# A change to a kernel

A Trainium2 kernel in raw Bass. Each change is traced through the code before it is run; then its result is given, and at the end why.

## The inputs

From the reference program:

~~~python
D_MODEL = 2048
BATCH = 1
SEQ = 512
DEPTH = 1
HEAD_DIM = 128
MIX_WIDTH = D_MODEL
N_RET_HEADS = MIX_WIDTH // HEAD_DIM // 2
N_DIFF_HEADS = MIX_WIDTH // HEAD_DIM // 2
RET_DK = HEAD_DIM
RET_DV = HEAD_DIM
RET_WIDTH = N_RET_HEADS * RET_DV
DIFF_DQK = HEAD_DIM // 2
DIFF_DV = HEAD_DIM
DIFF_WIDTH = N_DIFF_HEADS * DIFF_DV
D_FF = 4 * D_MODEL
RET_CHUNK = 128
Q_BLOCK = 128
ROPE_THETA = 500000.0
RET_THETA = 10000.0
DIFF_ROT_DIM = DIFF_DQK // 4
NORM_EPS = 1e-6
GN_EPS = 1e-5
IN_SPLITS = (RET_WIDTH, RET_WIDTH, RET_WIDTH, RET_WIDTH,
             N_DIFF_HEADS * 2 * DIFF_DQK, N_DIFF_HEADS * 2 * DIFF_DQK, DIFF_WIDTH)
IN_WIDTH = sum(IN_SPLITS)
kernel_name = "hybrid_retention_diffattn_block"
_drawn_inputs = setup_inputs
def setup_inputs(seed: int = 0) -> dict:
    key = jax.random.key(seed)
    ks = jax.random.split(key, 18)
    f32 = jnp.float32
    x = jax.random.normal(ks[0], (BATCH, SEQ, D_MODEL), f32)
    c = jax.random.normal(ks[1], (BATCH, D_MODEL), f32)
    w_ada = jax.random.normal(ks[2], (DEPTH, D_MODEL, 6 * D_MODEL), f32) * (0.5 * D_MODEL ** -0.5)
    b_ada = jax.random.normal(ks[3], (DEPTH, 6 * D_MODEL), f32) * 0.02
    norm1_w = 1.0 + 0.05 * jax.random.normal(ks[4], (DEPTH, D_MODEL), f32)
    norm2_w = 1.0 + 0.05 * jax.random.normal(ks[5], (DEPTH, D_MODEL), f32)
    w_in = jax.random.normal(ks[6], (DEPTH, D_MODEL, IN_WIDTH), f32) * D_MODEL ** -0.5
    ret_gn_w = 1.0 + 0.05 * jax.random.normal(ks[7], (DEPTH, RET_WIDTH), f32)
    diff_lq1 = 0.1 * jax.random.normal(ks[8], (DEPTH, DIFF_DQK), f32)
    diff_lk1 = 0.1 * jax.random.normal(ks[9], (DEPTH, DIFF_DQK), f32)
    diff_lq2 = 0.1 * jax.random.normal(ks[10], (DEPTH, DIFF_DQK), f32)
    diff_lk2 = 0.1 * jax.random.normal(ks[11], (DEPTH, DIFF_DQK), f32)
    diff_subln_w = 1.0 + 0.05 * jax.random.normal(ks[12], (DEPTH, DIFF_WIDTH), f32)
    w_out = jax.random.normal(ks[13], (DEPTH, MIX_WIDTH, D_MODEL), f32) * MIX_WIDTH ** -0.5
    w_mlp1 = jax.random.normal(ks[14], (DEPTH, D_MODEL, D_FF), f32) * D_MODEL ** -0.5
    w_mlp2 = jax.random.normal(ks[15], (DEPTH, D_FF, D_MODEL), f32) * D_FF ** -0.5
    final_norm_w = 1.0 + 0.05 * jax.random.normal(ks[16], (D_MODEL,), f32)
    return {"x": x, "c": c, "w_ada": w_ada, "b_ada": b_ada, "norm1_w": norm1_w,
            "norm2_w": norm2_w, "w_in": w_in, "ret_gn_w": ret_gn_w,
            "diff_lq1": diff_lq1, "diff_lk1": diff_lk1, "diff_lq2": diff_lq2,
            "diff_lk2": diff_lk2, "diff_subln_w": diff_subln_w, "w_out": w_out,
            "w_mlp1": w_mlp1, "w_mlp2": w_mlp2, "final_norm_w": final_norm_w}
def setup_inputs(seed=0):
    import zlib
    import numpy as np
    out = dict(_drawn_inputs(seed))
    spreads = {}
    factors = {'norm1_w': 3.733,
     'ret_gn_w': 8.0,
     'diff_lq1': 5.977,
     'diff_lk1': 64.0,
     'diff_lq2': 64.0,
     'diff_subln_w': 32.2,
     'norm2_w': 8.0,
     'diff_lk2': 8.0}
    for name, (base, spread) in spreads.items():
        noise = np.random.default_rng([zlib.crc32(name.encode()), seed]).standard_normal(out[name].shape)
        drawn = base * np.exp(spread * noise) if base else spread * noise
        out[name] = __import__('jax').numpy.asarray(drawn.astype(out[name].dtype))
    for name, factor in factors.items():
        out[name] = (out[name] * factor).astype(out[name].dtype)
    return out
~~~

## The kernel

This version passes the check below. Parts that the changes do not touch are left out, as marked.

~~~python
from contextlib import ExitStack
import numpy as np
import concourse.bass as bass
from concourse import mybir
F32 = mybir.dt.float32
F32R = mybir.dt.float32r
BF16 = mybir.dt.bfloat16
ALU = mybir.AluOpType
ACT = mybir.ActivationFunctionType
AX_X = mybir.AxisListType.X
P128 = 128
D = 2048
TOK = 512
# ... lines 14 to 20 left out
HALF = D // 2
# ... lines 22 to 31 left out
BLOCKS = 8
CHUNK = BLOCKS * P128
NRAW = 4
# ... lines 35 to 37 left out
MLP_GROUPS = FF // P128 // BLOCKS
# ... lines 39 to 65 left out
def ada_phase(h):
    if not isinstance(h, int):
# ... lines 68 to 82 left out
STRIP = [0, 512, 896, 1152]
STRIPS = 1280
ROWS = [0, 128, 384, 768]
V_B1, V_B, V_N1, V_N2, V_FIN, V_HEAD = 0, 32, 96, 112, 128, 144
N_VEC = 160
FORMS = (1, 2, 6, 5, 7, 3, 4)
MADE_FORMS = (5, 6, 3, 7, 1, 2, 4)
N_FORMS = len(FORMS)
FOLDED = MLP_GROUPS - 1
UNITS = 2 * FOLDED
STEPS = 2 * N_FORMS
N_STEPS = STEPS * UNITS
C_UP_END = C_MLP + 2 * BLOCKS * MLP_GROUPS
LAST_STAGES = ((("form", 5),), (("form", 6),), (("form", 3),), (("form", 7), ("piece", 0)), (("form", 1),),
               (("form", 2), ("piece", 1)), (("form", 4),), (("piece", 2),), (("piece", 3),))
STAGED_LAST = [stage for tile in LAST_STAGES for stage in tile]
LAST0 = N_FORMS * (FOLDED - 1)
N_STAGED = LAST0 + len(STAGED_LAST)
PAIR_OF = ((0, 1), (2, 2), (0, 1), (3, 3), (0, 1), (3, 3), (0, 1))
# ... lines 102 to 110 stand in the diff
def form_stage(g, form):
    if isinstance(g, int) and g == FOLDED - 1:
        return LAST0 + STAGED_LAST.index(("form", form))
    return N_FORMS * g + MADE_FORMS.index(form)
def piece_stage(q):
    return LAST0 + STAGED_LAST.index(("piece", q))
def down_row(g, m):
    return PER_GROUP * g + (C_MLP + 2 * BLOCKS + m)
def last_stages(tt):
    before = sum(len(stages) for stages in LAST_STAGES[:tt])
    return [(LAST0 + before + i, (LAST0 + before + i) % 2, kind, form) for i, (kind, form) in enumerate(LAST_STAGES[tt])]
def landed_after(r):
    s = next(Count(C_UP_END + j) for j in range(NRAW) if Count(C_UP_END + j).place(NRAW) == r)
    return 16 * s.value(NRAW, 1)
def wd_slot(n):
    return (2, 3, 1, 0)[n % 4]
class Count:
    def __init__(self, base, *terms):
        self.base, self.terms = base, terms
    def __add__(self, n):
        return Count(self.base + n, *self.terms)
    def value(self, per=1, add=0):
        total = self.base // per + add
# ... lines 134 to 148 left out
def made(s):
    if s.above(FIRST):
        return s.value(1, 1 - len(WHOLE))
    return SPLIT.index(s.base) + 1
def w_place(s):
    return (s + (KT - len(WHOLE))).place(NW) if s.above(FIRST) else SPLIT.index(s.base) % NW
def w_before(s):
# ... lines 156 to 158 left out
    i = chunks.index(s.base) - NW
    return chunks[i] + 1 if i >= 0 else None
def block_kernel(nc, x_t, c, ada, weights, vecs, lams, rot, decay, ident_in, mask_in, out):
    with ExitStack() as ctx:
        def sb(name, shape, dt=F32):
            return ctx.enter_context(nc.sbuf_tensor(name, shape, dt))
        def sem(name):
            return ctx.enter_context(nc.semaphore(name))
# ... lines 167 to 169 left out
        raw = sb("raw", [P128, NRAW, CHUNK])
        w_hi = sb("w_hi", [P128, NW, CHUNK], F32R)
        w_lo = sb("w_lo", [P128, NW, CHUNK], F32R)
# ... lines 173 to 202 left out
        pair, row = [P128, 2, TOK], [P128, TOK]
        sq, sq_head, ve = in_turn([("sq", pair, F32)], [("sq_head", row, F32), ("ve", row, F32)])
        hf, o_sb, sq_hi = in_turn([("hf", pair, F32)], [("o_sb", row, F32), ("sq_hi", row, F32R)])
        rot_a, rot_b = sb("rot_a", row), sb("rot_b", row)
        ones = rot_a[:, 0:P128]
        ssq, rs0 = in_turn([("ssq", row, F32)], [("rs0", row, F32)])
        r_all, rs1 = in_turn([("r_all", row, F32)], [("rs1", row, F32)])
        sq_lo = sb("sq_lo", row, F32R)
# ... lines 211 to 254 left out
        A_RAW, A_ACT_HI, A_ACT_LO, A_XY, A_SQ, A_ROT, A_TOP, KIB = 17408, 50176, 82944, 115712, 150528, 158720, 168960, 1024
# ... lines 256 to 260 left out
        quarters = [at("quarter_a1", [P128, 4, BLOCKS, P128], A_XY), at("quarter_a2", [P128, 4, BLOCKS, P128], A_RAW),
                    at("quarter_b1", [P128, 4, BLOCKS, P128], A_TOP + 16 * KIB),
                    at("quarter_b2", [P128, 4, BLOCKS, P128], A_TOP + 32 * KIB)]
        both = at("both", [P128, 4, 4, P128], A_TOP + 48 * KIB)
        wd_hi2 = at("wd_hi2", [P128, 2, CHUNK], A_TOP, F32R)
        wd_lo2 = at("wd_lo2", [P128, 2, CHUNK], A_TOP + 8 * KIB, F32R)
# ... lines 267 to 277 left out
        staged_kept = nc.dram_tensor("staged_kept", (N_STAGED, P128, 2048), F32, kind="Internal").ap()
# ... lines 279 to 285 left out
        def form_weights(j, form, kp):
            first, second = quarters[2 * j], quarters[2 * j + 1]
            low, high = slice(2 * kp, 2 * kp + 2), slice(4 + 2 * kp, 6 + 2 * kp)
            return {1: first[:, :, low], 2: first[:, :, high], 6: first[:, :, low], 5: both[:, :, low],
                    7: second[:, :, low], 3: second[:, :, high], 4: first[:, :, high]}[form]
# ... lines 291 to 298 left out
        raw_landed = [sem(f"raw_landed{i}") for i in range(NRAW)]
# ... lines 300 to 323 left out
        newton, half_ready, turned = sem("newton"), sem("half_ready"), sem("turned")
        first_ln, first_exp, first_newton = sem("first_ln"), sem("first_exp"), sem("first_newton")
        rotated_hi, rotated = sem("rotated_hi"), sem("rotated")
        wide_read = sem("wide_read")
        sq_lo_ready = sem("sq_lo_ready")
        y_part_ready, y_dif_ready, root_gated = sem("y_part_ready"), sem("y_dif_ready"), sem("root_gated")
        top_ready, ntop_ready, prob_ready = sem("top_ready"), sem("ntop_ready"), sem("prob_ready")
        top2_ready, ntop2_ready, prob2_ready = sem("top2_ready"), sem("ntop2_ready"), sem("prob2_ready")
        rtotal_ready, r_first_ready = sem("rtotal_ready"), sem("r_first_ready")
        second_ready, diff_ready, diff_turned = sem("second_ready"), sem("diff_ready"), sem("diff_turned")
        bank_free = [sem(f"bank_free{i}") for i in range(4)]
        relu_ready, usq_ready = sem("relu_ready"), sem("usq_ready")
        tile_half_done, x_last_ready = sem("tile_half_done"), sem("x_last_ready")
        hf_half_ready, act_hi_half_ready, act_half_ready = sem("hf_half_ready"), sem("act_hi_half_ready"), sem("act_half_ready")
        x_saved = sem("x_saved")
        sum_made, part_hi_ready, part_ready = sem("sum_made"), sem("part_hi_ready"), sem("part_ready")
        part_saved = [sem(f"part_saved{i}") for i in range(2)]
        quarter_landed = [sem(f"quarter_landed{i}") for i in range(4)]
        form_landed = [sem(f"form_landed{i}") for i in range(N_FORMS)]
# ... lines 343 to 348 stand in the diff
        last_gated, last_whole, y_meant, y_weighted = sem("last_gated"), sem("last_whole"), sem("y_meant"), sem("y_weighted")
        scaled_v, scaled_s = sem("scaled_v"), sem("scaled_s")
        out_written = sem("out_written")
        block = ctx.enter_context(nc.Block())
        @block.sync
        def _(sp):
            def load_raw(s):
                r = s.place(NRAW)
                before = s + -NRAW
                if not s.terms and before.base in WHOLE:
                    sp.wait_ge(chunk_done, before.base + 1)
                elif s.above(NRAW):
                    sp.wait_ge(lo_ready, made(before))
                sp.dma_start(raw[:, r], weights[s.value()]).then_inc(raw_landed[r], 16)
            def load_ada(a):
                r = ada_place(a)[0]
                ring = NADA if a.above(A_RET) else NADA_1
                if a.above(ring):
                    sp.wait_ge(dot_done, a.value(1, 1 - ring))
# ... lines 368 to 376 left out
            def load_phase(h, s0, slots):
                part = 0
                for j in range(len(slots)):
# ... lines 380 to 383 left out
                    if j == 2 and (not isinstance(h, int) or h < NRET):
# ... lines 385 to 388 left out
            for k in range(KT):
                for a in (2 * k, 2 * k + 1):
                    if a in HALF_ROWS:
                        load_ada_halves(HALF_ROWS.index(a))
# ... lines 393 to 404 left out
            with sp.Fori(EARLY + 1, NRET) as h:
# ... lines 406 to 410 left out
            with sp.Fori(0, 10) as i:
# ... lines 412 to 423 left out
            def load_up(s, row):
                r = s.place(NRAW)
                sp.wait_ge(lo_ready, made(s + -NRAW))
                sp.dma_start(raw[:, r], weights[row]).then_inc(raw_landed[r], 16)
            def load_quarter(q, row):
                sp.dma_start(quarters[q][:].rearrange("p m k c -> p m (k c)"),
                             weights[bass.ds(row, 4)].rearrange("m p c -> p m c")).then_inc(quarter_landed[q], 16)
            def load_form(pos, stage):
                sp.dma_start(form_sb[pos][:].rearrange("p k e t -> p (k e t)").bitcast(F32), staged_kept[stage])\
                    .then_inc(form_landed[pos], 16)
            def load_piece(q):
                sp.dma_start(piece_sb[q][:].rearrange("p k e t -> p (k e t)").bitcast(F32), staged_kept[piece_stage(q)])\
                    .then_inc(piece_landed[q], 16)
            def load_x_piece(i):
                part, d = i // 4, i % 4
                if i >= 2:
                    sp.wait_ge(x_turned, i - 1)
                sp.dma_start(x_piece[:, i % 2], x_kept[4 * d:4 * d + 4, :, half_tokens(part)].rearrange("k p t -> p k t"))\
                    .then_inc(x_piece_landed[i % 2], 16)
            def next_unit(v, q, row1, row2):
                sp.wait_ge(dlo_ready, STEPS * v - 2)
# ... lines 445 to 454 stand in the diff
                for j in range(16):
                    load_up(Count(C_MLP + j, (16, g)), PER_GROUP * g + (C_MLP + j))
            sp.wait_ge(x_saved, 16)
            load_quarter(0, down_row(0, 0))
            sp.wait_ge(part_saved[0], 16 * 4)
            sp.wait_ge(part_saved[1], 16 * 3)
            for pos in range(3):
# ... lines 462 to 467 stand in the diff
                sp.wait_ge(lo_ready, made(s + -NRAW))
                sp.dma_start(quarters[1][:, r].rearrange("p k c -> p (k c)"), weights[down_row(0, 8 + r)])\
                    .then_inc(raw_landed[r], 16)
            sp.wait_ge(chunk_done, C_UP_END)
            for pos in range(3, N_FORMS):
                load_form(pos, form_stage(0, FORMS[pos]))
            for i in range(2):
# ... lines 475 to 488 stand in the diff
            for q in range(4):
                sp.wait_ge(d_done, STEPS * (UNITS - 1) + 2 * q + 2)
                load_piece(q)
            sp.wait_ge(d_done, STEPS * (UNITS - 1) + 10)
            load_x_piece(0)
            load_x_piece(1)
            sp.wait_ge(dlo_ready, N_STEPS)
            for i in (2, 3):
                load_quarter(i, down_row(FOLDED, 4 * i))
            for i in range(4, 8):
                sp.wait_ge(dlo_ready, N_STEPS + 4 * (i - 3))
                load_quarter(i % 4, down_row(FOLDED, 4 * (i % 4)))
                load_x_piece(i - 2)
            load_x_piece(6)
            load_x_piece(7)
            def store(tb, cols, scaled, count):
                sp.wait_ge(scaled, count)
                sp.dma_start(out[tb * P128:(tb + 1) * P128, cols], y_acc[:, tb, cols]).then_inc(out_written, 16)
# ... lines 507 to 518 left out
        def _(pe):
# ... lines 520 to 539 left out
            def first_chunk(k):
# ... lines 541 to 549 left out
                pe.wait_ge(act_ready, SPLIT.index(k) + 1)
# ... lines 551 to 578 left out
            def whole_chunk(k):
                pe.wait_ge(raw_landed[k % NRAW], 16 * (k // NRAW + 1))
                pe.wait_ge(h_ready, WHOLE.index(k) + 1)
                for i in range(BLOCKS):
                    mm = pe.matmul(bank[i][:], raw[:, k % NRAW, i * P128:(i + 1) * P128], xy[:, k],
# ... lines 584 to 658 left out
            def ret_scores(hp):
                pe.wait_ge(q_ready, hp + 1)
                pe.wait_ge(k_ready, hp + 1)
                if not isinstance(hp, int) or hp > 0:
# ... lines 663 to 716 left out
            def first_tile_chunk(s, half):
                def low_half(k):
                    return (act_ready, len(SPLIT) + RESTS.index(k) + 1) if k in WHOLE else None
# ... lines 720 to 722 left out
            def project(h, s0, slots, stage):
                head1 = isinstance(h, int) and h == 1
                for j in range(slots):
                    at = j - 1 if head1 else j
                    late = stage is ret_stage and (at == 0 or at == 4 and not head1)
                    if at in stage and not late:
                        stage[at](h - 1)
# ... lines 730 to 735 left out
                    if late:
                        if head1 and at == 0:
                            pe.wait_ge(gate_ready, 1 + EARLY)
                        stage[at](h - 1)
# ... lines 740 to 752 left out
            with pe.Fori(EARLY + 1, NRET) as h:
# ... lines 754 to 756 left out
            with pe.Fori(0, 3) as i:
# ... lines 758 to 786 left out
            def form_chunk(v, j, pos, kp):
                i = 2 * pos + kp
                n, place = STEPS * v + i, STEPS * j + i
                pair = PAIR_OF[pos][j]
                pe.wait_ge(dhi_ready, n + 1)
                high, low = wd(True, place), wd(False, place)
                for kk in range(2):
                    cols = slice(kk * TOK, (kk + 1) * TOK)
                    for t in range(2):
                        tokens = slice(t * P128, (t + 1) * P128)
                        start = pos in STARTS and kp == 0 and kk == 0
                        pe.matmul(bank[2 * pair + t][:], form_sb[pos][:, 2 * kp + kk, 0, tokens], high[:, cols],
                                  start=start, stop=False, skip_group_check=True)
                        pe.matmul(bank[2 * pair + t][:], form_sb[pos][:, 2 * kp + kk, 1, tokens], high[:, cols],
                                  start=False, stop=False, skip_group_check=True)
                pe.wait_ge(dlo_ready, n + 1)
                for kk in range(2):
                    cols = slice(kk * TOK, (kk + 1) * TOK)
                    for t in range(2):
                        tokens = slice(t * P128, (t + 1) * P128)
                        mm = pe.matmul(bank[2 * pair + t][:], form_sb[pos][:, 2 * kp + kk, 0, tokens], low[:, cols],
                                       start=False, stop=kp == 1 and kk == 1, skip_group_check=True)
                mm.then_inc(d_done, 1)
            def unit(g, j):
                v = 2 * g + j
                for pos in range(N_FORMS):
                    if j == 0:
                        pe.wait_ge(form_landed[pos], 16 * g + 16)
                    if not isinstance(v, int) or N_FORMS * v + TAKEN_BEFORE[pos] > 0:
                        pe.wait_ge(p_taken, N_FORMS * v + TAKEN_BEFORE[pos])
                    if isinstance(v, int) and v < 2 and pos == 0:
                        pe.wait_ge(relu_ready, BLOCKS * MLP_GROUPS - 2 + 2 * v)
                    for kp in range(2):
                        form_chunk(v, j, pos, kp)
# ... lines 821 to 832 left out
            with pe.Fori(1, MLP_GROUPS) as g:
                with pe.Fori(0, 2) as q:
# ... lines 835 to 838 left out
            with pe.Fori(1, FOLDED) as g:
                for j in range(2):
                    unit(g, j)
            def last_product(i, kps):
# ... lines 843 to 845 left out
                for kp in kps:
# ... lines 847 to 859 left out
                    pe.wait_ge(dlo_ready, n + 1)
# ... lines 861 to 908 left out
        def _(act):
            def round_w(s):
                r, w = s.place(NRAW), w_place(s)
                act.wait_ge(raw_landed[r], 16 * s.value(NRAW, 1))
# ... lines 913 to 952 left out
            def take_gate(h, source, done, count):
                act.wait_ge(done, count)
                to = xy[:, NRET + h] if isinstance(h, int) else xy[:, bass.ds(h + NRET, 1)].squeeze(1)
                nc.scalar.activation(to, source[:], ACT.Silu).then_inc(gate_ready, 1)
            def take_v(h, s_end):
                act.wait_ge(chunk_done, s_end.value())
                if not isinstance(h, int) or h > 0:
# ... lines 960 to 974 left out
            def take_o(hp):
# ... lines 976 to 978 left out
                if not isinstance(hp, int) or hp >= 1:
# ... lines 980 to 1018 left out
            def head(h, s0, slots, stage):
                for j in range(slots):
                    head1 = isinstance(h, int) and h == 1
# ... lines 1022 to 1026 left out
                    if at in stage:
                        stage[at](h - 1)
                    if j == 5 and stage is ret_stage:
# ... lines 1030 to 1068 left out
            act.wait_ge(act_ready, len(SPLIT) + RESTS.index(11) + 1)
# ... lines 1070 to 1079 left out
            with act.Fori(EARLY + 1, NRET) as h:
# ... lines 1081 to 1085 left out
            with act.Fori(0, 3) as i:
# ... lines 1087 to 1134 left out
            def take_u(m, t, s_end, spare=None):
                act.wait_ge(chunk_done, s_end.value())
                if not isinstance(m, int) or m >= 2:
                    act.wait_ge(usq_ready, m - 1)
                nc.scalar.activation(relu[:, t % 2], bank[t if spare is None else spare][:], ACT.Relu).then_inc(relu_ready, 1)
            def stage_hi(stage, slot, kind, form, g, par):
                if not isinstance(stage, int) or stage >= 2:
                    act.wait_ge(part_saved[slot], (stage - slot) // 2 * 16 if isinstance(stage, int) else 8 * (stage - slot))
                if kind == "piece":
                    act.wait_ge(usq_ready, BLOCKS * FOLDED + 2 * form + 2)
                    nc.scalar.activation(staged_pieces[:, slot, :, 0], up_sb[1][:, 2 * form:2 * form + 2], ACT.Copy)\
                        .then_inc(part_hi_ready, 1)
                elif form in (1, 2, 4):
                    act.wait_ge(usq_ready, 8 * g + 8)
                    nc.scalar.activation(staged[:, slot, :, 0], up_block(par, form), ACT.Copy).then_inc(part_hi_ready, 1)
                else:
                    n = MADE_FORMS.index(form)
                    act.wait_ge(sum_made, 4 * g + n + 1)
                    nc.scalar.activation(staged[:, slot, :, 0], sums[:, n % 2], ACT.Copy).then_inc(part_hi_ready, 1)
            def d_hi(v, j, i):
                pos, kp = i // 2, i % 2
                n, form, g_of = STEPS * v + i, FORMS[pos], j
                first = isinstance(v, int) and v == 0
                if first and i < 2:
                    act.wait_ge(part_ready, LAST0 + STAGED_LAST.index(("form", 4)) + 1)
                elif first and i < 4:
                    act.wait_ge(chunk_done, C_UP_END)
                else:
                    act.wait_ge(d_done, n - 3)
                if form in (1, 2):
# ... lines 1165 to 1172 stand in the diff
                    for r in range(NRAW):
                        act.wait_ge(raw_landed[r], landed_after(r))
                else:
                    act.wait_ge(quarter_landed[1], 8 * v)
            def up_tile(g, tt, s, stages, par):
                for half in range(2):
                    round_w(s + (half + 1))
                take_u(8 * g + tt, tt % 4, s + 2)
                for stage, slot, kind, form in stages:
                    stage_hi(stage, slot, kind, form, g - 1, par)
            for t in range(4):
                if t == 2:
                    round_w(Count(C_MLP + 9))
                take_u(t, t, Count(C_MLP + 8))
            for t in range(4):
                for half in range(2):
                    if not (t == 0 and half == 0):
                        round_w(Count(C_MLP + 8 + 2 * t + half + 1))
                take_u(4 + t, t, Count(C_MLP + 8 + 2 * t + 2), SPARE_UP if t == 0 else None)
            with act.Fori(0, 3) as i:
# ... lines 1193 to 1197 left out
            for tt in range(7):
                up_tile(FOLDED, tt, Count(C_MLP + 16 * FOLDED + 2 * tt), last_stages(tt), 0)
# ... lines 1200 to 1202 left out
            take_u(8 * FOLDED + 7, 3, Count(C_UP_END))
            for tt in (7, 8):
                d_hi(0, 0, tt - 5)
                for stage, slot, kind, form in last_stages(tt):
                    stage_hi(stage, slot, kind, form, FOLDED - 1, 0)
            for i in range(4, STEPS):
                d_hi(0, 0, i)
            for i in range(STEPS):
                d_hi(1, 1, i)
            with act.Fori(1, FOLDED) as g:
                for j in range(2):
                    for i in range(STEPS):
                        d_hi(2 * g + j, j, i)
            def last_hi(i, kp):
                n = N_STEPS + 4 * i + kp
                act.wait_ge(d_done, n - 3)
                act.wait_ge(quarter_landed[i % 4], 16 * (LANDED_BEFORE[i % 4] + i // 4 + 1))
                nc.scalar.activation(wd_by_tile(True, n), quarters[i % 4][:, :, 2 * kp:2 * kp + 2], ACT.Copy).then_inc(dhi_ready, 1)
# ... lines 1221 to 1247 left out
            row = y_acc[:, 3, 0:HALF]
            nc.scalar.activation(row, row, ACT.Copy, scale=tok_r[:, 3:4]).then_inc(scaled_s, 1)
            row = y_acc[:, 3, HALF:HALF + TOK]
            nc.scalar.activation(row, row, ACT.Copy, scale=tok_r[:, 3:4]).then_inc(scaled_s, 1)
        @block.vector
        def _(dve):
            def rest_w(s):
                r, w = s.place(NRAW), w_place(s)
                dve.wait_ge(hi_ready, made(s))
                nc.vector.tensor_tensor(w_lo[:, w], raw[:, r], w_hi[:, w].bitcast(F32), ALU.subtract).then_inc(lo_ready, 1)
            def dot_ada(a, to, start=0.0):
                r, landed = ada_place(a)
                dve.wait_ge(ada_landed[r], 16 * landed)
                nc.vector.tensor_tensor_reduce(ada_at(r), ada_at(r), silu_c[:], 1.0, start, ALU.mult, ALU.add, to)\
# ... lines 1262 to 1265 left out
            def half_dot(n, half):
                a = HALF_ROWS[n]
                dve.wait_ge(half_landed[2 * n + half], 16)
                row, cols = ada_at(a % NADA_1), slice(half * HALF, (half + 1) * HALF)
# ... lines 1270 to 1273 left out
                nc.vector.tensor_tensor_reduce(row[:, cols], row[:, cols], silu_c[:, cols], 1.0, start,
                                               ALU.mult, ALU.add, to).then_inc(dot_done if half else half_dotted, 1)
            def first_root():
                dve.wait_ge(first_exp, 1)
                nc.vector.scalar_tensor_tensor(tok_v[:], ps_a[:, 0:TB], NORM_EPS, tok_r[:], ALU.add, ALU.mult)\
# ... lines 1279 to 1282 left out
                nc.vector.scalar_tensor_tensor(tok_r[:], tok_v[:], 1.5, tok_r[:], ALU.add, ALU.mult).then_inc(tok_r_ready, 1)
            def token_mean(n):
                dve.wait_ge(mean_done, n)
                cols = norm_columns(n)
                nc.vector.tensor_scalar(tok_v[:, cols], ps_a[:, cols], NORM_EPS, None, ALU.add).then_inc(tok_v_ready, 1)
            def normed(n, k):
# ... lines 1289 to 1295 left out
                elif k >= 2:
                    dve.wait_ge(act_ready, 2 * KT + k - 1 if n else SPLIT.index(k - 2) + 1)
# ... lines 1298 to 1300 left out
            def modulated_rest(n, k):
                shift = mod1[:, k, 1:2] if n == 0 else modr[:, 1, k:k + 1]
                dve.wait_ge(act_hi_ready, 2 * KT * n + k + 1)
                nc.vector.scalar_tensor_tensor(act_lo[:, k], hf[:, k % 2], shift, act_hi[:, k].bitcast(F32),
                                               ALU.add, ALU.subtract).then_inc(act_ready, 1)
            def whole_rest(k):
                dve.wait_ge(h_ready, WHOLE.index(k) + 1)
# ... lines 1308 to 1317 left out
            def modulated_rest_part(k, part):
                cols = half_tokens(part)
                dve.wait_ge(*((act_hi_half_ready, k + 1) if part == 0 else (act_hi_ready, 2 * KT + k + 1)))
                nc.vector.scalar_tensor_tensor(act_lo[:, k, cols], hf[:, k % 2, cols], modr[:, 1, k:k + 1],
                                               act_hi[:, k, cols].bitcast(F32), ALU.add, ALU.subtract)\
                    .then_inc(act_half_ready if part == 0 else act_ready, 1)
            def residual_part(part):
                m, cols = KT - 1, half_tokens(part)
                dve.wait_ge(*((tile_half_done, 1) if part == 0 else (chunk_done, C_MLP)))
                nc.vector.scalar_tensor_tensor(xy[:, m, cols], bank[3 + 4 * part][:, cols], modr[:, 0, m:m + 1], xy[:, m, cols],
                                               ALU.mult, ALU.add).then_inc(bank_free[3] if part == 0 else x_last_ready, 1)
            def sum_square(m):
                dve.wait_ge(sq_ready, squares(m) + 1)
                if m % KT:
                    dve.wait_ge(ssq_ready, square_sums(m))
                    nc.vector.tensor_tensor(ssq, ssq, square_at(m), ALU.add).then_inc(ssq_ready, 1)
                else:
                    nc.vector.tensor_copy(ssq, square_at(m)).then_inc(ssq_ready, 1)
            def first_square_sums():
                dve.wait_ge(x_landed[0], 16)
                nc.vector.tensor_tensor(ssq, xy[:, 0], xy[:, 0], ALU.mult).then_inc(ssq_ready, 1)
                for n, m in enumerate(ADDED_SQUARES):
# ... lines 1340 to 1344 left out
                    nc.vector.tensor_tensor(ssq, ssq, square_at(m), ALU.add).then_inc(ssq_ready, 1)
# ... lines 1346 to 1348 left out
            def rotate(h, src, s_end, read, is_k, dif):
                n = 2 * h + is_k
                if isinstance(h, int) and h == 0:
# ... lines 1352 to 1356 left out
                if not isinstance(h, int) or h > 0:
# ... lines 1358 to 1372 left out
                nc.vector.tensor_tensor(rot_a, rot_a, rot_b, ALU.add).then_inc(rotated, 1)
# ... lines 1374 to 1390 left out
            def var_eps(hp):
                dve.wait_ge(var_done, hp + 1)
                nc.vector.tensor_scalar(ve, ps_c[:], 4.0, GN_EPS, ALU.mult, ALU.add).then_inc(ve_ready, 1)
            def refine_root(hp):
# ... lines 1395 to 1399 left out
                nc.vector.scalar_tensor_tensor(rs1, rs1, 1.5, rs0, ALU.add, ALU.mult).then_inc(rs_ready, 1)
            def finish_ret(hp):
# ... lines 1402 to 1404 left out
                if isinstance(hp, int):
                    weight, to, gate = vec[:, V_HEAD + hp:V_HEAD + hp + 1], xy[:, hp], xy[:, NRET + hp]
                else:
                    weight = vec[:, bass.ds(hp + V_HEAD, 1)]
                    to, gate = xy[:, bass.ds(hp, 1)].squeeze(1), xy[:, bass.ds(hp + NRET, 1)].squeeze(1)
# ... lines 1410 to 1412 left out
            def clamp_o(hp):
                dve.wait_ge(o_done, hp + 1)
                if not isinstance(hp, int) or hp > NRET:
                    dve.wait_ge(y_dif_ready, hp - NRET)
                nc.vector.tensor_scalar(o_sb, ps_a[:], SQUARE_TOP, -SQUARE_TOP, ALU.min, ALU.max).then_inc(o_ready, 1)
            def finish_dif(hp):
# ... lines 1419 to 1422 left out
                weight = vec[:, V_HEAD + hp:V_HEAD + hp + 1] if isinstance(hp, int) else vec[:, bass.ds(hp + V_HEAD, 1)]
                to = xy[:, hp] if isinstance(hp, int) else xy[:, bass.ds(hp, 1)].squeeze(1)
                nc.vector.scalar_tensor_tensor(to, o_sb, weight, rs1, ALU.mult, ALU.mult).then_inc(y_dif_ready, 1)
            def row_tops(hp, blocks, scores, found, ready):
# ... lines 1427 to 1429 left out
                for ib, banks, at in blocks:
                    n = (ib + 1) * P128
                    for comp, acc in enumerate(banks):
                        op = nc.vector.tensor_tensor_reduce(acc[:, at:at + n], acc[:, at:at + n], mask[:, TOK - n:], 1.0, FLOOR,
                                                            ALU.add, ALU.max, top[:, 4 * comp + ib:4 * comp + ib + 1])
# ... lines 1435 to 1450 left out
            def combine(hp):
                dve.wait_ge(second_ready, hp - NRET + 1)
                for ib in range(TB):
                    cols = slice(ROWS[ib], ROWS[ib] + (ib + 1) * P128)
                    op = nc.vector.scalar_tensor_tensor(prob[:, 0, cols], prob[:, 0, cols], rtotal[:, ib:ib + 1],
                                                        prob[:, 1, cols], ALU.mult, ALU.add)
# ... lines 1457 to 1466 left out
            def modulation_sum(col, width, dots):
                dve.wait_ge(dot_done, dots)
                flat = modr[:].rearrange("p a b -> p (a b)")
                to = flat[:, bass.ds(col, width)] if not isinstance(col, int) else flat[:, col:col + width]
                bias = vec[:, bass.ds(col + V_B, width)] if not isinstance(col, int) else vec[:, V_B + col:V_B + col + width]
                nc.vector.tensor_tensor(to, partr[:, 0:width], bias, ALU.add).then_inc(modr_ready, 1)
            def head_ret(h, s0, slots, dif=False):
                part = 0
                for j in range(len(slots)):
                    head1 = isinstance(h, int) and h == 1
# ... lines 1477 to 1483 left out
                    if j == 1:
                        if not isinstance(h, int) or h > 1:
# ... lines 1486 to 1495 left out
                    for _ in range(slots[j]):
                        modulation_rest(ada_phase(h) + part, part, h - 1 if part == 0 and not (isinstance(h, int) and h == 1) else None)
# ... lines 1498 to 1501 left out
                col = COLS_8 * h + (C_LOOP - COLS_8 * (EARLY + 1)) if not isinstance(h, int) else first.base - A_RET
                modulation_sum(col, sum(slots), end.value())
            def head_dif(h, s0):
                for j in range(6):
# ... lines 1506 to 1512 left out
                    if j == 3 and not (isinstance(h, int) and h == NRET + 1):
                        finish_dif(h - 2)
                    if j == 1:
                        factors(h - 1)
                        if isinstance(h, int) and h == NRET + 1:
# ... lines 1518 to 1541 left out
            for k in range(1, KT):
# ... lines 1543 to 1551 left out
                if 2 * k + 1 in HALF_ROWS:
                    half_dot(HALF_ROWS.index(2 * k + 1), 0)
                    half_dot(HALF_ROWS.index(2 * k + 1), 1)
# ... lines 1555 to 1571 left out
            with dve.Fori(EARLY + 1, NRET) as h:
# ... lines 1573 to 1577 left out
            for e in range(2):
                op = nc.vector.tensor_tensor_reduce(lam_prod[:, e], lam_in[:, 2 * e], lam_in[:, 2 * e + 1], 1.0, 0.0,
                                                    ALU.mult, ALU.add, lam_sum[:, e:e + 1])
# ... lines 1581 to 1588 left out
            nc.vector.scalar_tensor_tensor(amul[:, 1], modr[:, 2], 1.0, vec[:, V_N2:V_N2 + KT], ALU.add, ALU.mult)\
                .then_inc(scale_ready, 1)
            head_dif(NRET + 1, Count(C_DIF + 6))
            with dve.Fori(0, 3) as i:
# ... lines 1593 to 1624 left out
            def residual(part, m, t, s_end, spare=None):
                dve.wait_ge(chunk_done, s_end.value())
                if isinstance(m, int):
                    to, gate_col = xy[:, m], modr[:, part, m:m + 1]
                else:
                    to, gate_col = xy[:, bass.ds(m, 1)].squeeze(1), modr[:, part, bass.ds(m, 1)]
                nc.vector.scalar_tensor_tensor(to, bank[t if spare is None else spare][:], gate_col, to, ALU.mult, ALU.add)\
# ... lines 1632 to 1687 left out
            def sum_stage(form, g, par):
                n = MADE_FORMS.index(form)
# ... lines 1690 to 1695 left out
                elif form == 6:
                    op = nc.vector.scalar_tensor_tensor(to, other, -1.0, up_block(par, 1), ALU.mult, ALU.subtract)
                elif form == 3:
                    op = nc.vector.scalar_tensor_tensor(to, other, -1.0, up_block(par, 2), ALU.mult, ALU.subtract)
                else:
                    op = nc.vector.tensor_tensor(to, up_block(par, 1), up_block(par, 21), ALU.subtract)
                op.then_inc(sum_made, 1)
            def stage_lo(stage, slot, kind, form, par):
                dve.wait_ge(part_hi_ready, stage + 1)
                if kind == "piece":
                    to, whole, high = staged_pieces[:, slot, :, 1], up_sb[1][:, 2 * form:2 * form + 2], staged_pieces[:, slot, :, 0]
                elif form in (1, 2, 4):
                    to, whole, high = staged[:, slot, :, 1], up_block(par, form), staged[:, slot, :, 0]
                else:
                    to, whole, high = staged[:, slot, :, 1], sums[:, MADE_FORMS.index(form) % 2], staged[:, slot, :, 0]
                nc.vector.tensor_tensor(to, whole, high.bitcast(F32), ALU.subtract).then_inc(part_ready, 1)
            def d_lo(v, j, i):
                dve.wait_ge(dhi_ready, STEPS * v + i + 1)
                nc.vector.tensor_tensor(wd_by_tile(False, STEPS * j + i), form_weights(j, FORMS[i // 2], i % 2),
                                        wd_by_tile(True, STEPS * j + i).bitcast(F32), ALU.subtract).then_inc(dlo_ready, 1)
# ... lines 1716 to 1737 stand in the diff
                dve.wait_ge(d_done, STEPS * v + 2 * pos + 2)
                opening = isinstance(v, int) and v < 2
                if not opening or pos:
                    dve.wait_ge(p_taken, N_FORMS * v + pos)
                half, right, sign = TAKE[pos]
                cols = slice(HALF * right + TOK * j, HALF * right + TOK * (j + 1))
                for t in range(2):
                    to, product = y_acc[:, 2 * half + t, cols], bank[2 * PAIR_OF[pos][j] + t][:]
                    if opening and pos in (0, 2, 3, 6):
                        op = nc.vector.tensor_scalar(to, product, float(sign), None, ALU.mult)
                    else:
                        op = nc.vector.tensor_tensor(to, to, product, ALU.add if sign > 0 else ALU.subtract)
                op.then_inc(p_taken, 1)
            def unit(v, j, late=False):
                for i in range(2 if late else 0, STEPS):
                    d_lo(v, j, i)
                    for n in (FIRST_SUMS_AT if late else SUMS_AT).get(i, ()):
                        w_sum(v, j, n)
                    if i % 2 == 0 and i >= 4:
                        take_product(v, j, (i - 4) // 2)
                    elif i in (0, 2) and not late:
# ... lines 1759 to 1765 left out
            with dve.Fori(0, 3) as i:
# ... lines 1767 to 1776 left out
            for tt in range(8):
                if tt < 7:
                    for half in range(2):
                        rest_w(Count(C_MLP + 16 * FOLDED + 2 * tt + half + 1))
                else:
                    for stage, slot, kind, form in last_stages(6):
                        stage_lo(stage, slot, kind, form, 0)
# ... lines 1784 to 1786 left out
                square_relu(8 * FOLDED + tt, 1, tt, tt)
                if tt < 4:
                    sum_stage(MADE_FORMS[tt], FOLDED - 1, 0)
                if 0 < tt < 7:
                    for stage, slot, kind, form in last_stages(tt - 1):
                        stage_lo(stage, slot, kind, form, 0)
            for tt in (7, 8):
                for stage, slot, kind, form in last_stages(tt):
                    stage_lo(stage, slot, kind, form, 0)
# ... lines 1796 to 1799 left out
            with dve.Fori(1, FOLDED - 1) as g:
# ... lines 1801 to 1803 left out
            def last_lo(i, kp):
                n = N_STEPS + 4 * i + kp
                dve.wait_ge(dhi_ready, n + 1)
                nc.vector.tensor_tensor(wd_by_tile(False, n), quarters[i % 4][:, :, 2 * kp:2 * kp + 2],
                                        wd_by_tile(True, n).bitcast(F32), ALU.subtract).then_inc(dlo_ready, 1)
# ... lines 1809 to 1812 left out
            def take_last(i):
                dve.wait_ge(d_done, N_STEPS + 4 * i + 4)
                dve.wait_ge(p_taken, N_FORMS * UNITS + i)
                for t in range(2):
                    op = nc.vector.tensor_tensor(y_block(i, t), y_block(i, t), bank[2 * P_PAIRS[i % 2] + t][:], ALU.add)
                op.then_inc(p_taken, 1)
            def finish_y(i, taken):
# ... lines 1820 to 1826 left out
                for t in range(2):
                    op = nc.vector.tensor_tensor(y_block(i, t), y_block(i, t), bank[2 * X_PAIRS[i % 2] + t][:], ALU.add)
                op.then_inc(y_whole, 1)
            def mean_of_squares(part):
# ... lines 1831 to 1834 left out
                nc.vector.tensor_scalar(tok_v[:, cols], y_square[:, cols], 1.0 / D, NORM_EPS, ALU.mult, ALU.add)\
# ... lines 1836 to 1871 left out
            for t in range(2):
# ... lines 1873 to 1876 left out
                nc.vector.tensor_tensor(y_block(7, t), y_block(7, t), product, ALU.add).then_inc(last_whole, 1)
# ... lines 1878 to 1880 left out
            row = y_acc[:, 2, 0:HALF]
            nc.vector.tensor_scalar(row, row, tok_r[:, 2:3], None, ALU.mult).then_inc(scaled_v, 1)
            row, edge = y_acc[:, 2, HALF:HALF + TOK], slice(HALF + TOK, D)
            nc.vector.tensor_scalar(row, row, tok_r[:, 2:3], None, ALU.mult)
# ... lines 1885 to 1888 left out
        def _(pool):
# ... lines 1890 to 1900 left out
            def square_rest(hp):
                pool.wait_ge(sq_head_ready, hp + 1)
                nc.gpsimd.tensor_tensor(sq_lo, sq_head, sq_hi.bitcast(F32), ALU.subtract).then_inc(sq_lo_ready, 1)
            nc.gpsimd.memset(ln_shift[:], 0.5 * float(np.log(LN_SCALE))).then_inc(half_ready, 1)
            nc.gpsimd.memset(minus_half[:], -0.5).then_inc(half_ready, 1)
            nc.gpsimd.memset(ln_eps, NORM_EPS * LN_SCALE).then_inc(half_ready, 1)
            pool.wait_ge(half_ready, 3)
            rest_q(0)
            rest_k(0)
            for h in range(1, NRET + 1):
                rest_q(h)
                square_rest(h - 1)
                rest_k(h)
            for h in range(NRET + 1, NRET + NDIF):
                rest_q(h)
                square_rest(h - 1)
                rest_k(h)
            square_rest(NRET + NDIF - 1)
            token_root(2)
# ... lines 1920 to 1929 stand in the diff
    k, m = w.shape
    return w.reshape(k // P128, P128, m // P128, P128).transpose(0, 2, 1, 3)
def tile_chunks(blocks, ms):
    n_k = blocks.shape[0]
    b = blocks[:, ms].reshape(n_k // BLOCKS, BLOCKS, len(ms), P128, P128)
    return b.transpose(2, 0, 3, 1, 4).reshape(-1, P128, CHUNK)
def first_chunks(blocks, ms):
    return blocks[:, ms].transpose(0, 2, 1, 3).reshape(-1, P128, CHUNK)
def quad_chunks(blocks, ms):
    b = blocks[:, ms].reshape(8, 2, 4, P128, P128)
    return b.transpose(0, 3, 1, 2, 4).reshape(-1, P128, CHUNK)
def weight_chunks(w_in, w_out, w1, w2):
    b_in, b_out, b_up, b_down = (blocks_of(w) for w in (w_in, w_out, w1, w2))
    first = [0, NRET, 2 * NRET] + [3 * NRET + h for h in range(EARLY + 1)]
    order = [[h, NRET + h, 2 * NRET + h] + ([3 * NRET + h] if h > EARLY else []) for h in range(1, NRET)]
    order += [[4 * NRET + d, 4 * NRET + NDIF + d, 4 * NRET + 2 * NDIF + d] for d in range(NDIF)]
    parts = [first_chunks(b_in, first)] + [tile_chunks(b_in, ms) for ms in order]
    parts += [quad_chunks(b_out, [0, 1, 2, 3]), tile_chunks(b_out, list(range(4, KT)))]
    for g in range(MLP_GROUPS):
# ... lines 1949 to 1965 left out
def rotary_tables():
    f = np.float32
    pos = np.arange(TOK, dtype=f)
    out = np.zeros((2, 2, P128, TOK), f)
    inv = f(10000.0) ** (-np.arange(0, HD, 2, dtype=f) / f(HD))
    ang = inv[:, None] * pos[None, :]
# ... lines 1972 to 1975 left out
    ang = inv[:, None] * pos[None, :]
# ... lines 1977 to 1986 left out
def kernel(x, c, w_ada, b_ada, norm1_w, norm2_w, w_in, ret_gn_w, diff_lq1, diff_lk1, diff_lq2, diff_lk2,
# ... lines 1988 to 1991 left out
    arrays = {
# ... lines 1993 to 1995 left out
        "weights": weight_chunks(w_in[0], w_out[0], w_mlp1[0], w_mlp2[0]),
# ... lines 1997 to 2011 left out
~~~

## The check

Each version is built for the chip and then run in the instruction-level simulator with its race detector on. The run must end, and the outputs must be finite and agree with the reference within bounds. A version can fail by a data race, a semaphore race, a deadlock, NaN or inf, wrong values, a read of memory that it has not written, or a refusal by the build. The simulator fills memory that was never written with NaN and refuses most reads of bytes that still belong to an earlier tile.

## Change 1, to the kernel above

~~~diff
--- before.py
+++ after.py
@@ -102,9 +102,9 @@
 TAKEN_BEFORE = (-7, -5, 1, -1, 3, 4, 5)
 STARTS = (0, 1, 3)
 TAKE = ((0, 0, 1), (0, 0, 1), (0, 1, -1), (1, 1, -1), (1, 1, -1), (0, 1, -1), (1, 0, 1))
-SUM_ORDER = ((5, 0), (6, 0), (5, 1), (6, 1), (7, 0), (7, 1), (4, 0), (4, 1))
-SUMS_AT = {0: (0,), 1: (1,), 2: (2,), 3: (3,), 5: (4,), 7: (5,), 8: (6,), 9: (7,)}
-FIRST_SUMS_AT = {2: (0, 1), 3: (2, 3), 5: (4,), 7: (5,), 8: (6,), 9: (7,)}
+SUM_ORDER = ((6, 0), (6, 1), (4, 0), (4, 1))
+SUMS_AT = {1: (0,), 2: (1,), 7: (2,), 9: (3,)}
+FIRST_SUMS_AT = {2: (0,), 3: (1,), 7: (2,), 9: (3,)}
 P_PAIRS, X_PAIRS = (0, 2), (3, 1)
 ROW_BANKS = (6, 7, 2, 3)
 LANDED_BEFORE = (7, 6, 7, 7)
@@ -343,6 +343,8 @@
         piece_landed = [sem(f"piece_landed{i}") for i in range(4)]
         dhi_ready, dlo_ready, d_done = sem("dhi_ready"), sem("dlo_ready"), sem("d_done")
         w_summed, p_taken = sem("w_summed"), sem("p_taken")
+        both_based, both_ready = sem("both_based"), sem("both_ready")
+        seven_ready = [sem(f"seven_ready{j}") for j in range(2)]
         x_piece_landed = [sem(f"x_piece_landed{i}") for i in range(2)]
         x_turned, row_spread, row_ready = sem("x_turned"), sem("row_spread"), sem("row_ready")
         y_gated, y_whole, y_squared = sem("y_gated"), sem("y_whole"), sem("y_squared")
@@ -445,10 +447,15 @@
                 load_quarter(q + 1, row2)
                 sp.wait_ge(dlo_ready, STEPS * v)
                 load_quarter(q, row1)
+            def load_both(row):
+                sp.dma_start(both[:].rearrange("p m k c -> p m (k c)"),
+                             weights[bass.ds(row, 4), :, 0:TOK].rearrange("m p c -> p m c")).then_inc(both_based, 16)
             def next_forms(g):
                 for pos in range(N_FORMS):
                     sp.wait_ge(d_done, 2 * STEPS * g + (STEPS + 2 * pos + 2))
                     load_form(pos, form_stage(g + 1, FORMS[pos]))
+                    if pos == 3:
+                        load_both(down_row(g + 1, 0))
             for j in range(16):
                 load_up(Count(C_MLP + j), C_MLP + j)
             with sp.Fori(1, MLP_GROUPS - 1) as g:
@@ -462,6 +469,8 @@
                 load_form(pos, form_stage(0, FORMS[pos]))
             for j in range(16):
                 load_up(Count(C_MLP + 16 * FOLDED + j), C_MLP + PER_GROUP * FOLDED + j)
+            sp.wait_ge(part_ready, LAST0 + STAGED_LAST.index(("form", 7)) + 1)
+            load_both(down_row(0, 0))
             for j in range(4):
                 s = Count(C_UP_END + j)
                 r = s.place(NRAW)
@@ -475,14 +484,20 @@
                 sp.wait_ge(part_saved[i], 16 * ((N_STAGED + 1 - i) // 2))
             load_quarter(2, down_row(0, 4))
             load_quarter(3, down_row(0, 12))
+            sp.wait_ge(dlo_ready, 8)
+            load_both(down_row(0, 4))
             with sp.Fori(0, FOLDED - 2) as g:
                 next_unit(2 * g + 1, 0, down_row(g + 1, 0), down_row(g + 1, 8))
                 next_forms(g)
                 next_unit(2 * g + 2, 2, down_row(g + 1, 4), down_row(g + 1, 12))
+                sp.wait_ge(dlo_ready, STEPS * (2 * g + 2) + 8)
+                load_both(down_row(g + 1, 4))
             g = FOLDED - 2
             next_unit(2 * g + 1, 0, down_row(g + 1, 0), down_row(g + 1, 8))
             next_forms(g)
             next_unit(2 * g + 2, 2, down_row(g + 1, 4), down_row(g + 1, 12))
+            sp.wait_ge(dlo_ready, STEPS * (2 * g + 2) + 8)
+            load_both(down_row(g + 1, 4))
             sp.wait_ge(dlo_ready, STEPS * (UNITS - 1))
             for i in range(2):
                 load_quarter(i, down_row(FOLDED, 4 * i))
@@ -1165,8 +1180,12 @@
                     act.wait_ge(quarter_landed[2 * j], 8 * (v - j) + 16)
                 elif form == 3:
                     act.wait_ge(quarter_landed[2 * j + 1], 8 * (v - j) + 16) if j else second_quarter(v)
+                elif form == 5:
+                    act.wait_ge(both_ready, 16 * v + 16)
+                elif form == 7:
+                    act.wait_ge(seven_ready[j], 8 * (v - j) + 16)
                 else:
-                    act.wait_ge(w_summed, 8 * v + {6: 2, 5: 1, 7: 5, 4: 7}[form] + (kp if form in (7, 4) else 2 * kp))
+                    act.wait_ge(w_summed, 4 * v + {6: 1, 4: 3}[form] + kp)
                 nc.scalar.activation(wd_by_tile(True, STEPS * j + i), form_weights(j, form, kp), ACT.Copy).then_inc(dhi_ready, 1)
             def second_quarter(v):
                 if isinstance(v, int) and v == 0:
@@ -1716,22 +1735,19 @@
             def w_sum(v, j, n):
                 form, kp = SUM_ORDER[n]
                 to = form_weights(j, form, kp)
-                b11, b12, b21, b22 = (form_weights(j, f, kp) for f in (1, 7, 2, 3))
-                if form == 5:
+                b21, b22 = (form_weights(j, f, kp) for f in (2, 3))
+                if form == 6:
                     if isinstance(v, int) and v == 0:
                         for r in range(NRAW):
                             dve.wait_ge(raw_landed[r], landed_after(r))
                     else:
                         dve.wait_ge(quarter_landed[2 * j + 1], 8 * (v - j) + 16 * j)
-                    dve.wait_ge(quarter_landed[2 * j], 8 * (v - j) + 16)
-                    op = nc.vector.tensor_tensor(to, b11, b12, ALU.add)
-                elif form == 6:
-                    dve.wait_ge(w_summed, 8 * v + n)
+                    dve.wait_ge(both_ready, 16 * v + 16)
+                    dve.wait_ge(dlo_ready, STEPS * v + kp + 1)
                     op = nc.vector.tensor_tensor(to, form_weights(j, 5, kp), b22, ALU.add)
-                elif form == 7:
-                    op = nc.vector.tensor_tensor(to, b12, b22, ALU.add)
                 else:
-                    dve.wait_ge(w_summed, 8 * v + 2 * kp + 2)
+                    dve.wait_ge(w_summed, 4 * v + kp + 1)
+                    dve.wait_ge(dlo_ready, STEPS * v + kp + 3)
                     op = nc.vector.tensor_tensor(to, form_weights(j, 6, kp), b21, ALU.add)
                 op.then_inc(w_summed, 1)
             def take_product(v, j, pos):
@@ -1920,10 +1936,34 @@
             token_root(3)
             pool.wait_ge(hf_ready, 2 * KT)
             pool.dma_start(x_kept.rearrange("k p t -> p k t"), xy[:]).then_inc(x_saved, 16)
+            def add_both(v, row):
+                pool.wait_ge(both_based, 16 * v + 16)
+                pool.dma_start(both[:].rearrange("p m k c -> p m (k c)"),
+                               weights[bass.ds(row, 4), :, 0:TOK].rearrange("m p c -> p m c"), accum_op=ALU.add)\
+                    .then_inc(both_ready, 16)
+            def add_seven(v, j, row):
+                if isinstance(v, int) and v == 0:
+                    for r in range(NRAW):
+                        pool.wait_ge(raw_landed[r], landed_after(r))
+                else:
+                    pool.wait_ge(quarter_landed[2 * j + 1], 8 * (v - j) + 16 * j)
+                pool.dma_start(quarters[2 * j + 1][:, :, 0:4].rearrange("p m k c -> p m (k c)"),
+                               weights[bass.ds(row, 4), :, TOK:CHUNK].rearrange("m p c -> p m c"), accum_op=ALU.add)\
+                    .then_inc(seven_ready[j], 16)
             for stage in range(N_STAGED):
+                if stage == N_STAGED - 2:
+                    add_both(0, down_row(0, 8))
                 pool.wait_ge(part_ready, stage + 1)
                 pool.dma_start(staged_kept[stage], staged[:, stage % 2].rearrange("p k e t -> p (k e t)").bitcast(F32))\
                     .then_inc(part_saved[stage % 2], 16)
+            add_seven(0, 0, down_row(0, 8))
+            add_seven(1, 1, down_row(0, 12))
+            add_both(1, down_row(0, 12))
+            with pool.Fori(1, FOLDED) as g:
+                add_seven(2 * g, 0, down_row(g, 8))
+                add_both(2 * g, down_row(g, 8))
+                add_seven(2 * g + 1, 1, down_row(g, 12))
+                add_both(2 * g + 1, down_row(g, 12))
             token_root(4)
             token_root(5)
 def blocks_of(w):
~~~

### Trace

1. The diff, hunk by hunk.
- `SUM_ORDER`, `SUMS_AT` and `FIRST_SUMS_AT`: four DVE weight sums per unit instead of eight (6 and 4, two `kp` each).
- New semaphores `both_based`, `both_ready` and `seven_ready[0..1]`.
- SP: `load_both` writes `both` from columns 0:512 of four weight rows. It is called in `next_forms` at pos 3, once before the `C_UP_END` loads, and after `dlo_ready` thresholds.
- ACT `d_hi`: form 5 waits `both_ready`, form 7 waits `seven_ready[j]`, and forms 6 and 4 use `w_summed` at 4 per unit.
- DVE `w_sum`: forms 5 and 7 go, with new waits for 6 and 4.
- Pool: `add_both` and `add_seven` are accumulating DMAs, issued partly inside the staging loop and then in a `Fori(1, FOLDED)`.

2. Values. Form 5 was b11 + b12, where b11 is `first[:, :, 0:4]` and b12 is `second[:, :, 0:4]`. For v=0 the base is `down_row(0, 0)` and the addend `down_row(0, 8)`, columns 0:512, which are k blocks 0..3 of quarters 0 and 1. For v=1 the rows are 4 and 12, quarters 2 and 3. Form 7 was b12 + b22; `add_seven` adds columns 512:1024 of row 8 or 12 into `quarters[2j+1][:, :, 0:4]`. Does anything still need plain b12 there? The new `w_sum` takes only `(2, 3)`, and form 5 reads `both`. Form 6 is both + b22 and form 4 is form 6 + b21, as before. The values match.

3. Counts of `w_summed`. Form 6 kp 0/1 waits 4v+1 and 4v+2; form 4 waits 4v+3 and 4v+4. `SUM_ORDER` yields exactly that. Form 6 is summed after i=1 and 2 and needed at i=4,5. Form 4 is summed after i=7 and 9 and needed at i=12,13. In the late unit, form 6 comes after i=2 and 3. Could the form 6 sum destroy b11 early? It waits `dlo_ready` at 14v+kp+1, so form 1's `d_lo`, and through `dhi_ready` its `d_hi`, have finished. Form 4 overwrites b21 after 14v+kp+3, which is form 2's step 2+kp. The dropped `quarter_landed[2 * j]` wait is replaced transitively: `d_hi` of form 1 waits for it before raising `dhi_ready`.

4. `both_based` and `both_ready`. Bases run v=0 (16), v=1 (32), v=2 in `next_forms(0)` (48), v=3 (64), and so on. `add_both(v)` waits 16v+16, then adds; consumers wait `both_ready` 16v+16. A middle pair, g=3: base v=8 comes from `next_forms(3)`, and v=9 after `dlo_ready` 14*8+8 = 120. The last pair, g=5: v=12 and v=13, total 224 with FOLDED = 7. The pool loop g=1..6 covers v=2..13, so every base has one addend.

5. Is `both` overwritten while read? Its readers are `w_sum` of form 6 and form 5 at i=6,7. For odd v the base waits `dlo_ready` at 14(v-1)+8, so `d_lo` 7 is done and its `d_hi` earlier. The form 6 sums finished before `d_hi` 4 and 5, which waited on `w_summed`. For even v the base waits `d_done` at 28g+22, which is i=7 of v=2g+1. Both orders close. Two DMAs never share a count in flight, because each base needs the previous addend to have been consumed. The accumulate's read-and-later-write hazard, which the Trainium skill's DMA page warns of, is covered by the full-count wait on the base.

6. `add_seven`. v=0 waits all four `raw_landed[r]` at `landed_after(r)`, the values the DVE used for quarter 1. v=2 waits `quarter_landed[1]` at 16, the first regular load. v=1 waits `quarter_landed[3]` at 16, v=3 at 32. `seven_ready[0]` reads 16, 32 for v=0, 2 and ACT waits 8v+16; j=1 likewise gives 16 at v=1 and 32 at v=3. Reload of quarter 1 waits `dlo_ready` at 14(2g+1)-2 = 28g+12, which is after form 7 (i=8,9) and form 3 (i=10,11). So the accumulate cannot meet a reload. Form 3 and the form 6 sum read k 4..7, disjoint from the accumulate's 0..3.

7. First base against the staging tensors. `load_both(down_row(0, 0))` now writes `both` (A_TOP+48 KiB, 8 KiB) before staging ends, whereas the old first write came in the late unit. What lies there then? The declarations are left out. Known spans: `wd_hi2` and `wd_lo2` take 0..16 KiB, and `quarter_b1` and `quarter_b2` take 16..48 KiB; the latter pair is loaded only after all saves, and step 0 waits for form 4's staging. Those waits fit `up_sb` and `staged` in 0..48 KiB and leave `sums`, whose size would be 8 KiB, at 48. `sums` is last read by form 7's `stage_lo`: MADE_FORMS starts 5, 6, 3, 7 and the others read `up_block`. The wait is `part_ready` >= LAST0 + 3 + 1, exactly form 7. That closes it for `sums`; anything else there is unseen.

8. Deadlock, opening. SP reaches the `part_ready` wait after the last `load_up`; form 7's `stage_lo` runs at tt=4 and needs nothing later on SP. Pool stops at stage N_STAGED-2 for `both_based` 16. Form 7 is four stages into the last group, long before, so its saves are issued. Unit 0 form 6 needs `both_ready` 16, which needs no late unit. `add_seven(0, 0)` follows the saves and is needed at i=8.

9. Deadlock, steady. SP at `dlo_ready` 8: steps 0..7 of v=0 need forms, `both_ready` 16 and quarters already issued. Pool then needs quarter 3 (issued before that wait) and base 32. v=1 needs `both_ready` 32 at i=1. Next, `next_unit(1, ...)` waits 12 and 14, reached in v=0. `next_forms(0)` needs d_done 16..28, all in v=1. `next_unit(2, ...)` needs 26 and 28; the base for v=3 needs 36, in v=2, which has base 48, quarters and forms. Pool's order seven(2), both(2), seven(3), both(3) matches SP's. No cycle appears; `token_root(4)` is merely reached later on Pool.

10. Legality. Accumulate in DMA is SWDGE only, and Pool issues it. Both sides are F32, the partition is dim 0, runs are 512 elements, and each destination element is named once. The addend in HBM is an input that nobody writes. Register row indices through `bass.ds` match `load_quarter`'s form. Four more semaphores: the full list is not printed. SBUF does not grow.

11. After the last unit. Other tensors may overlie `both`, such as `x_piece`, loaded at `d_done` 14*13+10. `both` is finished at step 7 of v=13, so even that overlap is ordered.

12. Weighing. No wrong count, value, cycle or unordered access was found in the printed lines. The riskiest new access is the early first write of `both`, closed by the `part_ready` wait on form 7 as far as the layout can be inferred. The remaining doubt is that hidden layout and the builder's handling of accumulating DMAs in a Pool loop. The forecast is a pass.

Verdict before the run: it passes the check (chance of passing: 83 in 100).

### Result

The version passed the check. It also gave the right result on a Trainium2 chip.

## Why change 1 passed

A near version failed with a semaphore race:

~~~text
SemaphoreRace: Pool (I-11472) increments semaphore 238:seven_ready from 16 to 32 and is not ordered after Activation (I-8182)'s wait for it >= 16, which can be met by Pool (I-11470) (incremented it to 16) and also by this update: on hardware the wait may pass after either.
~~~

From that version to this one:

~~~diff
--- before.py
+++ after.py
@@ -344,5 +344,6 @@
         dhi_ready, dlo_ready, d_done = sem("dhi_ready"), sem("dlo_ready"), sem("d_done")
         w_summed, p_taken = sem("w_summed"), sem("p_taken")
-        both_based, both_ready, seven_ready = sem("both_based"), sem("both_ready"), sem("seven_ready")
+        both_based, both_ready = sem("both_based"), sem("both_ready")
+        seven_ready = [sem(f"seven_ready{j}") for j in range(2)]
         x_piece_landed = [sem(f"x_piece_landed{i}") for i in range(2)]
         x_turned, row_spread, row_ready = sem("x_turned"), sem("row_spread"), sem("row_ready")
@@ -1183,5 +1184,5 @@
                     act.wait_ge(both_ready, 16 * v + 16)
                 elif form == 7:
-                    act.wait_ge(seven_ready, 16 * v + 16)
+                    act.wait_ge(seven_ready[j], 8 * (v - j) + 16)
                 else:
                     act.wait_ge(w_summed, 4 * v + {6: 1, 4: 3}[form] + kp)
@@ -1743,7 +1744,9 @@
                         dve.wait_ge(quarter_landed[2 * j + 1], 8 * (v - j) + 16 * j)
                     dve.wait_ge(both_ready, 16 * v + 16)
+                    dve.wait_ge(dlo_ready, STEPS * v + kp + 1)
                     op = nc.vector.tensor_tensor(to, form_weights(j, 5, kp), b22, ALU.add)
                 else:
                     dve.wait_ge(w_summed, 4 * v + kp + 1)
+                    dve.wait_ge(dlo_ready, STEPS * v + kp + 3)
                     op = nc.vector.tensor_tensor(to, form_weights(j, 6, kp), b21, ALU.add)
                 op.then_inc(w_summed, 1)
@@ -1947,5 +1950,5 @@
                 pool.dma_start(quarters[2 * j + 1][:, :, 0:4].rearrange("p m k c -> p m (k c)"),
                                weights[bass.ds(row, 4), :, TOK:CHUNK].rearrange("m p c -> p m c"), accum_op=ALU.add)\
-                    .then_inc(seven_ready, 16)
+                    .then_inc(seven_ready[j], 16)
             for stage in range(N_STAGED):
                 if stage == N_STAGED - 2:
~~~

The easiest break is the count that tells Activation the form 7 addend has landed. `add_seven(0, 0, ...)` and `add_seven(1, 1, ...)` stand back to back on Pool. The second waits only for `quarter_landed[3]` at 16, neither for the first's completion nor for Activation's use of it. With a single `seven_ready`, the near version left the second DMA's increment from 16 to 32 ordered neither after the first DMA's increment nor after Activation's wait for >= 16. That is the message's pair: Pool I-11472 against Activation I-8182, which I-11470 was meant to satisfy. The DMA page adds the chip's side: two DMAs in flight on one semaphore can fill a count together before the first has fully landed.

This version has `seven_ready = [sem(f"seven_ready{j}") for j in range(2)]` and waits `8 * (v - j) + 16`. Within one `j`, the next increment is ordered. For v=2 Pool waits `quarter_landed[1]` at 16, whose load follows `dlo_ready` 12, and steps 8 and 9 of v=0, form 7, lie before it. For v=3 it waits `quarter_landed[3]` at 32, whose load follows `dlo_ready` 26, past v=1's form 7 at counts 23 and 24. The rule comes from the message, with support from the page.

The trace in hindsight. The forecast was right. Step 6 decided it: its reload threshold of 28g+12, after form 7, recounts correctly and also orders the semaphore reuse. It drew only the data conclusion, "the accumulate cannot meet a reload", and did not ask whether `add_seven(1, 1, ...)` could disturb v=0's wait; step 5 asked that only for `both`. Step 7 rested on left-out declarations and a guessed place for `sums`. The passing run settles, for the simulator, that layout and the accumulating DMAs in the Pool loop, doubts of step 12; the right result on the chip was observed separately.

To carry over. When DMAs that may be in flight together signal one semaphore, check that each later increment is ordered after the wait on the earlier count or after the increments which that wait counts; if only alternate ones are ordered, check that each alternating slot has its own semaphore and recounted thresholds.
